# A change to a kernel

A Trainium2 kernel in raw Bass. Each change is traced through the code before it is run; then its result is given, and at the end why.

## The inputs

From the reference program:

~~~python
D_MODEL = 1024
BATCH = 1
SEQ = 256
DEPTH = 1
POOL_WIDTH = D_MODEL // 2
POOL_WINDOWS = (2, 4, 8, 16)
N_POOL_GROUPS = len(POOL_WINDOWS)
POOL_GROUP = POOL_WIDTH // N_POOL_GROUPS
N_HEADS = 8
HEAD_DIM = 64
ATTN_WIDTH = N_HEADS * HEAD_DIM
MOBA_BLOCK = 256
MOBA_TOPK = 3
Q_CHUNK = 32
D_FF = 4 * D_MODEL
N_BRANCHES = 2
IN_WIDTH = POOL_WIDTH + 3 * ATTN_WIDTH + N_BRANCHES * D_MODEL
EPS = 1e-6
NEG = -1e30
DEPTH_2 = 2
MIX_WIDTH = D_MODEL
CONV_WIDTH = MIX_WIDTH // 2
ATT_WIDTH = MIX_WIDTH - CONV_WIDTH
N_ATT_HEADS = ATT_WIDTH // HEAD_DIM
N_CONV_GROUPS = CONV_WIDTH // HEAD_DIM
CONV_K = 3
N_MEM = 256
N_XHEADS = 4
XHEAD_DIM = D_MODEL // N_XHEADS
D_FF_2 = 2816
Q_BLOCK = 128
IN_COLS = 3 * CONV_WIDTH + 3 * ATT_WIDTH + N_ATT_HEADS
SPLITS = [CONV_WIDTH, 2 * CONV_WIDTH, 3 * CONV_WIDTH,
          3 * CONV_WIDTH + ATT_WIDTH, 3 * CONV_WIDTH + 2 * ATT_WIDTH,
          3 * CONV_WIDTH + 3 * ATT_WIDTH]
_drawn_inputs = setup_inputs
def setup_inputs(seed=0):
    out = dict(first_inputs(seed))
    for name, value in second_inputs(seed + 1).items():
        if name != "x":
            out[name + "_2"] = value
    return out
def setup_inputs(seed=0):
    import zlib
    import numpy as np
    out = dict(_drawn_inputs(seed))
    spreads = {}
    factors = {'b_gate': 8.0,
     'pool_scale': 2.986,
     'norm_mix_post': 2.843,
     'norm_mlp_pre': 3.272,
     'norm_mlp_post': 3.352,
     'g_xattn_2': 7.108,
     'g_mem_2': 4.807}
    for name, (base, spread) in spreads.items():
        noise = np.random.default_rng([zlib.crc32(name.encode()), seed]).standard_normal(out[name].shape)
        drawn = base * np.exp(spread * noise) if base else spread * noise
        out[name] = __import__('jax').numpy.asarray(drawn.astype(out[name].dtype))
    for name, factor in factors.items():
        out[name] = (out[name] * factor).astype(out[name].dtype)
    return out
~~~

## The kernel

This version passes the check below. Parts that the changes do not touch are left out, as marked.

~~~python
from contextlib import ExitStack
import numpy as np
import concourse.bass as bass
from concourse import mybir
F32 = mybir.dt.float32
F32R = mybir.dt.float32r
ALU = mybir.AluOpType
ACT = mybir.ActivationFunctionType
AX = mybir.AxisListType
P = 128
D = 1024
S = 256
TOK = S // P
KT = D // P
BT = KT // 2
HEADS, DH = 8, 64
# ... lines 17 to 28 left out
TRI = 3 * P
# ... lines 30 to 39 left out
assert LAYER % RING == 0 and MID % RING == 0 and FFN % RING == 0
C_MIXPRE, C_MLPPRE, C_PSCALE, C_B1 = 0, 8, 16, 20
# ... lines 42 to 62 stand in the diff
    def __init__(self, sem, names):
        self.sem, self.names, self.at = sem, names, 0
        assert len(set(names)) == len(names), names
    def upto(self, name, layer=0):
        return layer * len(self.names) + self.names.index(name) + 1
# ... lines 68 to 73 left out
def program(nc, x, mem, stream, cols, consts, sel, poolmat, poolw, gate_bias, post_gain, final_gain, out):
    with ExitStack() as ctx:
        def sb(name, shape, dt=F32):
            return ctx.enter_context(nc.sbuf_tensor(name, shape, dt))
# ... lines 78 to 86 left out
        sT_hi, sT_lo = sb("sT_hi", [P, 8, S], F32R), sb("sT_lo", [P, 8, S], F32R)
        cst = sb("cst", [P, P + TRI + TRI + S])
        ident = cst[:, 0:P]
        negdist = cst[:, P:P + TRI]
        mask = cst[:, P + TRI:P + 2 * TRI]
        upto = cst[:, P + 2 * TRI:P + 2 * TRI + S]
        sel_r = sb("sel_r", [P, HEADS, P], F32R)
        ones = sb("ones", [P, 2])
        consts2 = sb("consts2", [P, 4, 2])
        colsA = sb("colsA", [P, C_B1 + LAYERS * L_COLS])
        colsL = sb("colsL", [P, L_COLS])
        gfin = sb("gfin", [P, D])
        scratch = sb("scratch", [P, D])
        stat = sb("stat", [P, 6, 6])
        soft = sb("soft", [P, 2, 16])
        inv_row = sb("inv_row", [P, S])
        inv_sq, inv_mem = sb("inv_sq", [P, S]), sb("inv_mem", [P, S])
# ... lines 104 to 112 stand in the diff
        qkT = sb("qkT", [P, 2, 4, S])
        Pb = sb("Pb", [P, 4, 512])
        PTb = sb("PTb", [P, 4, 512])
        cu = sb("cu", [P, 2, TOK, 512])
        zb_tok = sb("zb_tok", [P, TOK, 512])
        uT = sb("uT", [P, 4, 2 + S])
        accT = sb("accT", [P, 4, S])
        kTx = sb("kTx", [P, KT, S])
        Vx = sb("Vx", [P, TOK, D])
        q_tok, k_tok = qk_tok[:, 0], qk_tok[:, 1]
        qT, kT = qkT[:, 0], qkT[:, 1]
        zcT = cu[:, 0].rearrange("p t n -> p (t n)").rearrange("p (c n) -> p c n", c=4)
        ysum, osum = zcT[:, 0, :], zcT[:, 1, :]
        zbT = zb_tok[:, :, :].rearrange("p t n -> p (t n)").rearrange("p (c n) -> p c n", c=4)
        xqT = qkT[:, :, :, :].rearrange("p a k n -> p (a k) n")
# ... lines 128 to 134 stand in the diff
        gates[0] = kTx[:, 0:4, :].rearrange("p k n -> p (k n)").rearrange("p (t n) -> p t n", t=TOK)
        gates[1] = kTx[:, 4:8, :].rearrange("p k n -> p (k n)").rearrange("p (t n) -> p t n", t=TOK)
# ... lines 137 to 140 left out
        yT = PTb[:, 2:4, :].rearrange("p a n -> p (a n)").rearrange("p (c n) -> p c n", c=4)
# ... lines 142 to 152 left out
        ps = ctx.enter_context(nc.psum_tensor("ps", [P, 8, 512], F32))
# ... lines 154 to 156 left out
        ident_in, cst_in, cols_in, pool_in, gbias_in, mem_in, gpost_in, gfin_in, out_sem = (
            sem(n) for n in ("ident_in", "cst_in", "cols_in", "pool_in", "gbias_in", "mem_in", "gpost_in", "gfin_in", "out_sem"))
        sel_in_sbuf = sem("sel_in_sbuf")
        table_ready = sem("table_ready")
        set_ready = sem("set_ready")
# ... lines 162 to 180 left out
        b_pe, b_act, b_dve = Steps(sem("b_pe"), B1_PE), Steps(sem("b_act"), B1_ACT), Steps(sem("b_dve"), B1_DVE)
        l_pe, l_act, l_dve = Steps(sem("l_pe"), L_PE), Steps(sem("l_act"), L_ACT), Steps(sem("l_dve"), L_DVE)
# ... lines 183 to 259 left out
        def _(pe):
            def mm(bank_ap, lh, rh, start, stop):
# ... lines 262 to 268 stand in the diff
                wh = w_hi[:, slot(c), :].rearrange("p (k n) -> p k n", k=4)
                wl = w_lo[:, slot(c), :].rearrange("p (k n) -> p k n", k=4)
# ... lines 271 to 327 left out
            def flipped(r3, c, part, banks, tiles=None, half_sem=None):
# ... lines 329 to 360 left out
                else:
                    if tiles is not None:
                        pe.wait_ge(turn_lo, tiles + BT)
                    for f in range(4):
                        for k in range(4):
                            last = one(k, f)
                        if f == 1 and half_sem is not None:
# ... lines 368 to 415 left out
            def turn(src, banks, wait=None):
                for k in range(KT):
                    if wait is not None:
# ... lines 419 to 424 left out
            def scores(hp, forget):
# ... lines 426 to 430 left out
                if forget:
                    for e in range(2):
                        for t, (o0, nk) in enumerate(((0, P), (P, S))):
                            last = mm(ps[:, 4 + e, o0:o0 + nk], sel_r[:, 2 * hp + e, :], cT[:, 0:nk], False, t == 1)
                return last
            def prob_turn(hp):
                for e in range(2):
                    for b in range(3):
                        last = nc.tensor.transpose(ps[:, 4 + e, b * P:(b + 1) * P],
# ... lines 440 to 445 stand in the diff
                        last = mm(ps[e * DH:(e + 1) * DH, 7, q0:S], v_tok[:, t, h * DH:(h + 1) * DH],
                                  PTb[:, 2 * (hp % 2) + e, p0:p1], t == 0, t == 1)
                return last
            A, B, N, U = (0, 1), (2, 3), (4, 5, 6, 7), (0, 1, 2, 3)
            BB = lambda n: b_dve.upto(n)
            pe.wait_ge(set_ready, 2)
# ... lines 452 to 459 left out
            pe.wait_ge(b_act.sem, b_act.upto("p"))
            pe.wait_ge(pool_in, 48)
            for g in range(4):
                o = ps[:, 6 + g // 2, (g % 2) * S:(g % 2) * S + S]
                pm = pmat if g < 2 else pmat2
                o0 = (g % 2) * TRI
# ... lines 466 to 470 left out
            pe.wait_ge(b_dve.sem, BB("yT"))
# ... lines 472 to 475 left out
            pe.wait_ge(b_dve.sem, BB("qT"))
            wide(0, 6, 0, B)
            wide(0, 7, 1, B)
            for i in range(8):
                hp = i // 2
                if i == 2:
                    pe.wait_ge(b_act.sem, b_act.upto("v"))
                if i == 0:
                    pe.wait_ge(b_dve.sem, BB("kT"))
                if i in (4, 6):
                    pe.wait_ge(b_dve.sem, BB(f"gate{hp - 2}"))
                wide(0, 8 + i, i % 2, (A, B)[hp % 2])
                if i % 2 == 0:
                    if hp:
                        pe.wait_ge(b_dve.sem, BB(f"PT{hp - 1}"))
# ... lines 491 to 497 stand in the diff
                pe.wait_ge(b_dve.sem, BB("PT3"))
                values(3).then_inc(b_pe.sem, b_pe.one("PV3"))
            tall(0, 16, 0, 0, True, False, sT_hi, sT_lo, between=values3)
            tall(0, 17, 2, 0, False, True, sT_hi, sT_lo)
            pe.wait_ge(b_dve.sem, BB("oT_lo3"))
            tall(0, 18, 4, 4, True, False, sT_hi, sT_lo)
            tall(0, 19, 6, 4, False, True, sT_hi, sT_lo)
            turn(m_tok, (0, 1, 2, 3), wait=lambda k: pe.wait_ge(b_dve.sem, BB("mh0" if k < 4 else "mh1")))
# ... lines 506 to 531 left out
            with pe.Fori(0, 2) as r:
                for b in range(3):
                    c = c0 + 6 + 4 * b
                    up(r * 4, c, r * 3, b + 2)
# ... lines 536 to 542 stand in the diff
                    fb = l * (2 * FB)
                    f0 = which * FB
# ... lines 545 to 547 left out
                    def gate_up(r3, c, jr, j, tiles=None):
                        if tiles is not None:
# ... lines 550 to 572 left out
                def wait_act(n):
                    pe.wait_ge(l_act.sem, l_act.upto(n, l))
                def wait_dve(n):
                    pe.wait_ge(l_dve.sem, l_dve.upto(n, l))
# ... lines 577 to 587 left out
                for k in range(KT):
                    fw = w_hi[:, slot(m0 + 4), k * F_STEP:k * F_STEP + P]
                    mm(ps[:, 4, 0:S], fw, xT_hi[:, k, :], k == 0, False)
                    last = mm(ps[:, 4, 0:S], fw, xT_lo[:, k, :], False, k == KT - 1)
                last.then_inc(unit_used, 1)
                wait_dve("qT")
                wide(L3, m0 + 5, 0, A)
                wide(L3, m0 + 6, 1, A)
                wait_dve("kT")
                flipped(L3, m0 + 7, 0, B)
                flipped(L3, m0 + 8, 1, B)
                wait_dve("cT")
# ... lines 600 to 606 stand in the diff
                values(0).then_inc(l_pe.sem, l_pe.one("PV0"))
# ... lines 608 to 614 stand in the diff
                values(1).then_inc(l_pe.sem, l_pe.one("PV1"))
                scores(2, True).then_inc(l_pe.sem, l_pe.one("S2"))
                pe.wait_ge(mem_in, l * 16 + 32)
                def mem_wait(k):
# ... lines 619 to 637 stand in the diff
                values(3).then_inc(l_pe.sem, l_pe.one("PV3"))
                wait_dve("KT0")
                wide(L3, m0 + 17, 0, A)
                wide(L3, m0 + 18, 1, A)
                wait_dve("KT1")
                wide(L3, m0 + 19, 0, B)
                wide(L3, m0 + 20, 1, B)
                wait_dve("V0")
                for i, row in enumerate((ysum, osum)):
# ... lines 647 to 649 left out
                last.then_inc(l_pe.sem, l_pe.one("ssq"))
                wait_dve("ycT_lo")
                wait_dve("oT_lo3")
                tall(L3, m0 + 21, 0, 4, True, False, sT_hi, sT_lo)
                tall(L3, m0 + 22, 2, 4, False, True, sT_hi, sT_lo)
                wait_dve("ssq")
                wait_act("V1")
# ... lines 657 to 665 left out
                def x_scores(h):
                    if h == 0:
                        wait_act("xqT0")
# ... lines 669 to 711 left out
        def _(act):
            copy, square, exp = ACT.Copy, ACT.Square, ACT.Exp
            def round_unit(r3, c, width=UNIT):
                act.wait_ge(unit_landed[slot(c)], landed(r3, c))
                if not (isinstance(r3, int) and c < RING):
                    act.wait_ge(unit_used, upto_unit(r3, c - RING))
                nc.scalar.activation(w_hi[:, slot(c), 0:width], raw[:, slot(c), 0:width], copy).then_inc(unit_hi, 1)
# ... lines 719 to 728 left out
            def squares(src, tile, before):
                for t in range(TOK):
# ... lines 731 to 736 left out
                    nc.scalar.activation(out_, ap, square, accum_out=stat[:, tile, t:t + 1]).then_inc(sums, 1)
            def product_squares(i, last_unit, before):
                for q in range(4):
# ... lines 740 to 744 left out
                    nc.scalar.activation(scratch[:, 0:512], ps[:, 4 + q, :], square,
                                         accum_out=part[:, q:q + 1]).then_inc(sums, 1)
            def probs(hp):
                for e in range(2):
                    h = 2 * hp + e
                    for t, (o0, nk) in enumerate(((0, P), (P, S))):
                        pr = Pb[:, 2 * (hp % 2) + e, o0:o0 + nk]
# ... lines 752 to 759 stand in the diff
            def used(r3, c):
                act.wait_ge(unit_used, upto_unit(r3, c))
            def projected(banks, dst, tile):
                for t in range(TOK):
                    last = nc.scalar.activation(dst(t), ps[:, banks[t], :], copy, scale=rs(tile, t))
# ... lines 765 to 767 left out
            def wait_pe1(n):
                act.wait_ge(b_pe.sem, b_pe.upto(n))
            def wait_dve1(n):
                act.wait_ge(b_dve.sem, b_dve.upto(n))
            def did1(ins, n):
                ins.then_inc(b_act.sem, b_act.one(n))
            act.wait_ge(set_ready, 1)
            nc.scalar.activation(scratch[:, 0:2], ones[:], copy).then_inc(table_ready, 1)
# ... lines 776 to 778 left out
            for k in range(4):
                nc.scalar.activation(w_hi[:, 0, k * 512:(k + 1) * 512], raw[:, 0, k * 512:(k + 1) * 512],
                                     copy).then_inc(first_hi if k < 3 else unit_hi, 1)
# ... lines 782 to 795 left out
            nc.scalar.activation(sel_r[:], sel_in, copy).then_inc(sel_ready, 1)
# ... lines 797 to 800 left out
            did1(last, "ypT_hi")
# ... lines 802 to 805 left out
            did1(projected(B, lambda t: v_tok[:, t, :], T_FFN), "v")
            round_unit(0, 10)
            for hp in range(PAIRS):
# ... lines 809 to 825 stand in the diff
            round_unit(0, 22)
# ... lines 827 to 834 left out
            def sq_round(jr, j, tile):
                act.wait_ge(sq_ready, jr + j + 1)
                nc.scalar.activation(sT_hi[:, tile:tile + 4, :], sq, copy).then_inc(sq_hi, 1)
            def half_cross(r3, c, jr, j, half, b=0):
# ... lines 839 to 844 left out
                nc.scalar.activation(tiles2(up_part[:, half, :]), cross_of(b + 2 * half), copy).then_inc(half_crossed, 1)
# ... lines 846 to 874 left out
            with act.Fori(0, LAYERS) as l:
                L3 = l * (LAYER // 3)
                def wait_pe(n):
                    act.wait_ge(l_pe.sem, l_pe.upto(n, l))
                def wait_dve(n):
                    act.wait_ge(l_dve.sem, l_dve.upto(n, l))
                def did(ins, n):
                    ins.then_inc(l_act.sem, l_act.one(n))
                def ffn(which, base):
# ... lines 884 to 894 left out
                    def hid_round(jr, j, k0=0):
                        act.wait_ge(hid_ready, fb + jr + (f0 + j + 1))
                        nc.scalar.activation(sT_hi[:, k0:k0 + 2, :], hid, copy).then_inc(hid_hi, 1)
                    def gate_crossing(jr, j, b=0):
# ... lines 899 to 901 left out
                        nc.scalar.activation(gate_cross, cross_of(b), copy).then_inc(gate_crossed, 1)
                    def up_crossing(r3, c, jr, j, b=0):
# ... lines 904 to 906 left out
                        nc.scalar.activation(up_cross, cross_of(b + 2), copy).then_inc(up_crossed, 1)
# ... lines 908 to 937 left out
                act.wait_ge(b_dve.sem, b_dve.upto("postmlp"))
# ... lines 939 to 949 left out
                nc.scalar.activation(forget_cols(w_hi, m0 + 4)[:, :, 0:HEADS], forget_raw(m0 + 4), copy).then_inc(unit_hi, 1)
# ... lines 951 to 953 left out
                wait_dve("fabs")
                did(nc.scalar.activation(f_exp[0:HEADS], f_abs[0:HEADS], exp, scale=-1.0), "fexp")
                act.wait_ge(l_act.sem, l_act.upto("fexp", l))
                did(nc.scalar.activation(f_ln[0:HEADS], f_exp[0:HEADS], ACT.Ln, bias=1.0), "fln")
# ... lines 958 to 961 left out
                wait_dve("cum")
                did(nc.scalar.activation(cT[0:HEADS, :], f_cum[0:HEADS], copy), "cT_hi")
                unit(10)
# ... lines 965 to 994 stand in the diff
                    last = nc.scalar.activation(sT_hi[:, c, :], accT[:, c, :], copy, scale=colsL[:, L_CONV + c:L_CONV + c + 1])
# ... lines 996 to 1002 stand in the diff
                used(L3, m0 + 20)
                did(projected(B, lambda t: Vx[:, t, 512:1024], T_MEM), "V1")
                for i in range(23, 27):
# ... lines 1006 to 1011 stand in the diff
                did(nc.scalar.activation(xqT[:, 0:4, :], two_banks(0), copy, scale=XDH ** -0.5), "xqT0")
# ... lines 1013 to 1015 left out
                for h in range(XH):
                    wait_dve(f"xneg{h}")
                    for t in range(TOK):
                        last = nc.scalar.activation(Pb[:, h, t * S:(t + 1) * S], ps[:, h, t * S:(t + 1) * S], exp,
# ... lines 1020 to 1030 left out
            for t in range(TOK):
                act.wait_ge(res_ready, res_of(LAYERS, -1) - 1 + t)
                act.wait_ge(sums, sums_of(LAYERS, 0) - 2 + t)
                nc.scalar.activation(scratch[:], res[:, t, :], square, accum_out=stat[:, T_XAT, t:t + 1]).then_inc(sums, 1)
            act.wait_ge(fin_gain, 1)
            act.wait_ge(rstd, rstd_done(ST_LAYER + LAYERS * NST))
            nc.scalar.activation(out_tok[:, 0, :], out_tok[:, 0, :], copy, scale=rs(T_XAT, 0)).then_inc(fin_ready[0], 1)
        @block.vector
        def _(dve):
            sub, mul, add, mx = ALU.subtract, ALU.mult, ALU.add, ALU.max
# ... lines 1041 to 1045 left out
            def rest(dst, src, hi, gain=None):
                if gain is None:
                    return nc.vector.tensor_tensor(dst, src, hi.bitcast(F32), sub)
                return stt(out=dst, in0=src, scalar=gain, in1=hi.bitcast(F32), op0=mul, op1=sub)
# ... lines 1050 to 1064 left out
            def maxima(hp, bias):
                for e in range(2):
                    h = 2 * hp + e
                    for t, (o0, nk) in enumerate(((0, P), (P, S))):
                        last = nc.vector.tensor_tensor_reduce(
                            out=Pb[:, 2 * (hp % 2) + e, o0:o0 + nk], in0=ps[:, 4 + e, o0:o0 + nk],
                            in1=bias(e)[:, o0:o0 + nk], scale=-1.0, scalar=BIG, op0=add, op1=ALU.min,
                            accum_out=soft[:, 0, 8 * t + h:8 * t + h + 1])
                return last
# ... lines 1074 to 1092 stand in the diff
            def wait_act1(n):
                dve.wait_ge(b_act.sem, b_act.upto(n))
            def wait_own1(n):
                dve.wait_ge(b_dve.sem, b_dve.upto(n))
            def did1(ins, n):
                ins.then_inc(b_dve.sem, b_dve.one(n))
# ... lines 1099 to 1120 left out
            did1(nc.vector.tensor_copy(yT, two_banks(6)), "yT")
# ... lines 1122 to 1124 left out
            wait_act1("ypT_hi")
            for g in range(4):
                last = rest(sT_lo[:, g, :], two_banks(4)[:, g, :], sT_hi[:, g, :], colsA[:, C_PSCALE + g:C_PSCALE + g + 1])
            did1(last, "ypT_lo")
            rest_unit(0, 7)
            used(0, 5)
            did1(nc.vector.tensor_tensor(kT, two_banks(0), over(inv_row, 4), mul), "kT")
            rest_unit(0, 8)
            rest_unit(0, 9)
            rest_unit(0, 10)
# ... lines 1135 to 1145 stand in the diff
                    dve.wait_ge(sums, 4)
                for t in range(TOK):
                    last = stt(out=gates[hp][:, t, :], in0=ps[:, (A, B)[hp % 2][t], :], scalar=rs(T_FFN, t),
                               in1=gbias[:, hp * 512:(hp + 1) * 512], op0=mul, op1=add)
# ... lines 1150 to 1160 stand in the diff
            wait_act1("sig3")
            used(0, 17)
            for half in range(2):
                for t in range(TOK):
                    last = nc.vector.tensor_tensor(m_tok[:, t, half * 512:half * 512 + 512], gates[half][:, t, :],
                                                   ps[:, 2 * half + t, :], mul)
            did1(last, "m1")
# ... lines 1168 to 1184 left out
            def post_norm(stat_i, gain, name, before):
# ... lines 1186 to 1193 left out
                for q in range(4):
                    half, t = divmod(q, TOK)
                    r = res[:, t, half * 512:half * 512 + 512]
                    stt(out=r, in0=Pb[:, q, :], scalar=rs(T_MIX, t), in1=r, op0=mul, op1=add).then_inc(res_ready, 1)
# ... lines 1198 to 1207 left out
            def squared(jr, j):
                if j or not isinstance(jr, int):
                    dve.wait_ge(sq_lo, jr + j)
                for half in range(2):
                    dve.wait_ge(half_summed, 2 * (jr + j) + half + 1)
                    stt(out=tiles2(relu[:, half, :]), in0=tiles2(up_whole[:, half, :]), scalar=0.0, in1=inv_both, op0=mx,
                        op1=mul).then_inc(relu_ready, 1)
                dve.wait_ge(relu_ready, 2 * (jr + j + 1))
                r = relu.rearrange("p a (k n) -> p (a k) n", k=2)
                nc.vector.tensor_tensor(sq, r, r, mul).then_inc(sq_ready, 1)
            def sq_rest(jr, j, tile):
                dve.wait_ge(sq_hi, jr + j + 1)
                rest(sT_lo[:, tile:tile + 4, :], sq, sT_hi[:, tile:tile + 4, :]).then_inc(sq_lo, 1)
# ... lines 1221 to 1252 left out
            with dve.Fori(0, LAYERS) as l:
                L3 = l * (LAYER // 3)
                def wait_pe(n):
                    dve.wait_ge(l_pe.sem, l_pe.upto(n, l))
                def wait_act(n):
                    dve.wait_ge(l_act.sem, l_act.upto(n, l))
                def wait_own(n):
                    dve.wait_ge(l_dve.sem, l_dve.upto(n, l))
                def did(ins, n):
                    ins.then_inc(l_dve.sem, l_dve.one(n))
                def onto_res(i, last_unit, base, scale):
                    for q in range(4):
# ... lines 1265 to 1270 left out
                        stt(out=r, in0=ps[:, base + q, :], scalar=scale(t), in1=r, op0=mul, op1=add).then_inc(res_ready, 1)
                def ffn(which, base):
# ... lines 1273 to 1277 left out
                    def gate_in(jr, j, inv=None, b=0):
# ... lines 1279 to 1284 left out
                        nc.vector.tensor_tensor(gate_scaled, gate_sum, inv_both, mul).then_inc(gate_by_rms, 1)
                    def hidden(jr, j, b=0):
# ... lines 1287 to 1293 left out
                        stt(out=hid, in0=up_sum, scalar=0.5, in1=gate_act, op0=mul, op1=mul).then_inc(hid_ready, 1)
                    def hid_rest(jr, j, k0=0):
                        dve.wait_ge(hid_hi, fb + jr + (f0 + j + 1))
                        rest(sT_lo[:, k0:k0 + 2, :], hid, sT_hi[:, k0:k0 + 2, :]).then_inc(hid_lo, 1)
# ... lines 1298 to 1331 left out
                did(nc.vector.tensor_tensor(inv_sq[:], inv_row[:], inv_row[:], mul), "inv_sq")
# ... lines 1333 to 1342 left out
                did(nc.vector.tensor_tensor(kT, two_banks(2), over(inv_row, 4), mul), "kT")
# ... lines 1344 to 1346 left out
                did(nc.vector.tensor_tensor(f_lo[hi], ps[lo, 4, 0:S], inv_row[lo, :], mul), "f_lo")
                did(nc.vector.tensor_tensor(f_hi[hi], ps[hi, 4, 0:S], inv_row[hi, :], mul), "f_hi")
                wait_own("f_hi")
# ... lines 1350 to 1353 left out
                wait_act("fln")
                did(stt(out=f_neg[hi], in0=f_all[hi], scalar=0.0, in1=f_ln[hi], op0=ALU.min, op1=sub, reverse1=True), "logf")
                wait_own("logf")
# ... lines 1357 to 1360 left out
                wait_act("cT_hi")
                did(nc.vector.tensor_tensor(cT[lo, :], f_cum[hi], cT[hi, :].bitcast(F32), sub), "cT")
# ... lines 1363 to 1366 left out
                did(nc.vector.memset(uT[:, :, 0:2], 0.0), "pad")
                did(masked(0), "soft0")
# ... lines 1369 to 1376 stand in the diff
                wait_act("zc")
                wait_own("inv_sq")
                did(nc.vector.tensor_tensor(zcT, zcT, over(inv_sq, 4), mul), "zcs")
# ... lines 1380 to 1400 stand in the diff
                def conv(tap):
                    for c in range(4):
                        w = colsL[:, L_WCONV + 4 * tap + c:L_WCONV + 4 * tap + c + 1]
                        src = uT[:, c, tap:tap + S]
                        if tap == 0:
                            last = nc.vector.tensor_scalar(accT[:, c, :], src, w, None, mul)
                        else:
                            last = stt(out=accT[:, c, :], in0=src, scalar=w, in1=accT[:, c, :], op0=mul, op1=add)
# ... lines 1409 to 1426 stand in the diff
                did(nc.vector.tensor_tensor(zbT, zbT, over(inv_row, 4), mul), "zbs")
                wait_own("cv0")
# ... lines 1429 to 1438 stand in the diff
                did(nc.vector.tensor_tensor(accT[:, :, :], accT[:, :, :], zbT, mul), "y")
                unit(18)
                wait_act("yc_hi")
                wait_own("y")
# ... lines 1443 to 1455 stand in the diff
                did(projected(A, lambda t: Vx[:, t, 0:512], T_MEM), "V0")
                unit(21)
                unit(22)
                wait_pe("ssq")
                nc.vector.tensor_copy(stat[:, T_CONV, 0:2], ps[:, 0, 0:4:2])
                did(nc.vector.tensor_copy(stat[:, T_ATT, 0:2], ps[:, 0, 4:8:2]), "ssq")
# ... lines 1462 to 1470 left out
                wait_own("resconv")
# ... lines 1472 to 1477 left out
                did(nc.vector.tensor_scalar(xqT[:, 4:6, :], tiles_of(2), XDH ** -0.5, None, mul), "xqT1")
                used(L3, m0 + 28)
                did(nc.vector.tensor_scalar(xqT[:, 6:8, :], tiles_of(3), XDH ** -0.5, None, mul), "xqT2")
# ... lines 1481 to 1488 left out
                def x_norm(h):
# ... lines 1490 to 1492 left out
                    for t in range(TOK):
                        pr = Pb[:, h, t * S:(t + 1) * S]
# ... lines 1495 to 1516 left out
            for t in range(TOK):
                dve.wait_ge(res_ready, res_of(LAYERS, -1) - 1 + t)
                nc.vector.tensor_tensor(out_tok[:, t, :], res[:, t, :], gfin[:], mul).then_inc(fin_gain, 1)
            dve.wait_ge(fin_gain, 2)
            dve.wait_ge(rstd, rstd_done(ST_LAYER + LAYERS * NST))
            nc.vector.tensor_scalar(out_tok[:, 1, :], out_tok[:, 1, :], rs(T_XAT, 1), None, mul).then_inc(fin_ready[1], 1)
# ... lines 1523 to 1533 stand in the diff
                pool.wait_ge(rstd, rstd_done(i) - 2)
                nc.gpsimd.tensor_tensor(mean, mean, consts2[:, 2, :], ALU.add).then_inc(rstd, 1)
# ... lines 1536 to 1542 left out
            for hp in range(PAIRS):
                if hp == 1:
                    pool.wait_ge(b_pe.sem, b_pe.upto("pool_mean"))
                if hp >= 2:
                    pool.wait_ge(b_dve.sem, b_dve.upto(f"soft{hp - 2}"))
# ... lines 1548 to 1558 left out
            with pool.Fori(0, LAYERS) as l:
                pool.wait_ge(turn_lo, turns_before(l, 0))
                nc.gpsimd.tensor_copy(colsL[:], colsA[:, bass.ds(l * L_COLS + C_B1, L_COLS)]).then_inc(cols_ready, 1)
                for i, (tile, n_sum, width) in enumerate((
                        (T_FFN, 0, D), (T_MIX, 1, D), (T_ATT, None, 512), (T_CONV, None, 512), (T_XAT, 2, D), (T_FFN, 3, D))):
                    if n_sum is None:
                        pool.wait_ge(l_dve.sem, l_dve.upto("ssq", l))
# ... lines 1566 to 1611 left out
def _constants():
# ... lines 1613 to 1618 left out
    upto = ok.T[0:P, :].astype(np.float32)
# ... lines 1620 to 1661 left out
~~~

## The check

Each version is built for the chip and then run in the instruction-level simulator with its race detector on. The run must end, and the outputs must be finite and agree with the reference within bounds. A version can fail by a data race, a semaphore race, a deadlock, NaN or inf, wrong values, a read of memory that it has not written, or a refusal by the build. The simulator fills memory that was never written with NaN and refuses most reads of bytes that still belong to an earlier tile.

## Change 1, to the kernel above

~~~diff
--- before.py
+++ after.py
@@ -42,21 +42,19 @@
 L_FFN1, L_MIX, L_MEM, L_XAT, L_FFN2, L_CONV, L_ATT, L_WCONV, L_BF, L_COLS = 0, 8, 16, 24, 32, 40, 44, 48, 60, 68
 B1_PE = ["pool_mean", "pool_mix", "S0", "PT0", "PV0", "S1", "PT1", "PV1", "S2", "PT2",
          "PV2", "S3", "PT3", "PV3"]
-B1_ACT = ["p", "ypT_hi", "v", "exp0", "oT_hi0", "exp1", "oT_hi1", "exp2", "oT_hi2", "exp3",
-          "sig0", "sig1", "sig2", "sig3", "oT_hi3"]
-B1_DVE = ["yT", "qT", "ypT_lo", "kT", "soft0", "gate0", "rinv0", "pn0", "PT0", "soft1", "oT_lo0", "gate1", "rinv1", "pn1", "PT1",
-          "soft2", "oT_lo1", "gate2", "rinv2", "pn2", "PT2", "soft3", "oT_lo2", "gate3", "rinv3", "pn3", "PT3", "oT_lo3",
+B1_ACT = ["p", "ypT_hi", "v", "exp0", "R0", "exp1", "oT_hi0", "R1", "exp2", "oT_hi1", "R2", "exp3", "oT_hi2",
+          "sig0", "sig1", "sig2", "sig3", "R3", "oT_hi3"]
+B1_DVE = ["yT", "qT", "ypT_lo", "kT", "soft0", "gate0", "rinv0", "PT0", "O0", "soft1", "gate1", "rinv1", "PT1", "oT_lo0",
+          "O1", "soft2", "gate2", "rinv2", "PT2", "oT_lo1", "O2", "soft3", "gate3", "rinv3", "PT3", "oT_lo2", "O3", "oT_lo3",
           "m1", "m2q0", "m2q1", "mh0", "m2q2", "m2q3", "mh1", "postmix", "postmlp"]
 L_PE = ["S0", "PT0", "PV0", "S1", "PT1", "PV1", "S2", "PT2", "PV2", "S3", "PT3", "PV3", "ssq",
         "XQ2", "SX0", "SX1", "SX2", "PX0", "SX3", "PX1", "PX2", "PX3"]
-L_ACT = ["fexp", "fln", "v", "cT_hi", "zc", "exp0", "oT_hi0", "osq0", "exp1", "zb", "oT_hi1", "osq1", "exp2",
-         "oT_hi2", "osq2", "exp3", "yc_hi", "ysq",
-         "oT_hi3", "osq3", "V1", "xqT0", "xexp0", "xexp1", "xexp2", "xexp3", "PX2", "PX3"]
-L_DVE = ["inv_sq", "qT", "bcol", "kT", "f_lo", "f_hi", "f", "fabs", "logf", "cum", "cT", "pad", "soft0", "rinv0", "pn0", "PT0",
-         "zcs", "u", "oT_lo0", "soft1",
-         "rinv1", "pn1", "PT1", "oT_lo1", "soft2", "rinv2", "pn2", "PT2", "cv0", "KT0", "oT_lo2", "soft3", "zbs", "cv1", "rinv3",
-         "pn3", "PT3",
-         "cv2", "y", "ycT_lo", "KT1", "oT_lo3", "ysum", "osum", "V0", "ssq", "resconv", "xqT1", "xqT2",
+L_ACT = ["fexp", "fln", "v", "cT_hi", "zc", "exp0", "R0", "exp1", "oT_hi0", "zb", "R1", "exp2", "oT_hi1", "R2", "exp3", "oT_hi2",
+         "yc_hi", "ysq", "R3", "oT_hi3", "osq", "V1", "xqT0", "xexp0", "xexp1", "xexp2", "xexp3", "PX2", "PX3"]
+L_DVE = ["inv_sq", "qT", "bcol", "kT", "f_lo", "f_hi", "f", "fabs", "logf", "cum", "cT", "pad", "soft0", "rinv0", "PT0",
+         "zcs", "u", "O0", "soft1", "rinv1", "PT1", "oT_lo0", "O1", "soft2", "rinv2", "PT2", "oT_lo1", "cv0", "KT0", "O2", "soft3",
+         "zbs", "cv1", "rinv3", "PT3", "oT_lo2", "cv2", "y", "ycT_lo", "O3", "KT1", "oT_lo3", "ysum", "osum", "V0", "ssq",
+         "resconv", "xqT1", "xqT2",
          "xm0", "xneg0", "xm1", "xneg1", "xr0", "xn0", "xm2", "xneg2", "xr1", "xn1", "PX0", "xm3", "xneg3", "xr2", "xn2", "PX1",
          "xr3", "xn3"]
 class Steps:
@@ -104,9 +102,9 @@
         part = sb("part", [P, 4])
         xmax = sb("xmax", [P, 2, 8])
         rinv = sb("rinv", [P, 16])
+        pair_inv = sb("pair_inv", [P, S])
         bcol = sb("bcol", [P, 1])
         bpick = sb("bpick", [P, HEADS])
-        nlf = sb("nlf", [P, TOK, P])
         cT = sb("cT", [P, S], F32R)
         qk_tok = sb("qk_tok", [P, 2, TOK, 512])
         v_tok = sb("v_tok", [P, TOK, 512])
@@ -128,7 +126,8 @@
         mem_tok = kTx[:, :, :].rearrange("p k n -> p (k n)").rearrange("p (t n) -> p t n", t=TOK)
         f_lo, f_hi, f_all, f_abs, f_exp, f_ln, f_neg, f_cum = (
             PTb[:, i // 2, (i % 2) * S:(i % 2) * S + S] for i in range(8))
-        osq, ysq = (a.rearrange("p t n -> p (t n)").rearrange("p (c n) -> p c n", c=4) for a in (q_tok, k_tok))
+        o_pair, ysq = (a.rearrange("p t n -> p (t n)").rearrange("p (c n) -> p c n", c=4) for a in (q_tok, k_tok))
+        osq = scratch[:].rearrange("p (c n) -> p c n", c=4)
         gate_sum, gate_act, up_sum, hid = (tiles2(Pb[:, i, :]) for i in range(4))
         gate_scaled, gate_cross, up_cross = (tiles2(PTb[:, i, :]) for i in range(3))
         gates = [None] * 4
@@ -262,7 +261,7 @@
                 return nc.tensor.matmul(bank_ap, lh, rh, start=start, stop=stop)
             def warm(n):
                 for _ in range(n):
-                    mm(ps[:, 0, 0:S], nlf[:, 0, :], nlf[:, :, :].rearrange("p t n -> p (t n)"), True, True)
+                    mm(ps[:, 0, 0:S], cT[:, 0:P].bitcast(F32), cT[:].bitcast(F32), True, True)
             def wide(r3, c, part, banks, tiles=None, first=False):
                 if not first:
                     pe.wait_ge(unit_lo, upto_unit(r3, c))
@@ -440,6 +439,8 @@
                                                    Pb[:, 2 * (hp % 2) + e, b * P:(b + 1) * P], ident)
                 return last
             def values(hp):
+                for t in range(TOK):
+                    nc.tensor.transpose(ps[:, 7, S + t * P:S + (t + 1) * P], pair_inv[:, t * P:(t + 1) * P], ident)
                 for t, (q0, p0, p1) in enumerate(((0, 0, S), (P, S, TRI))):
                     for e in range(2):
                         h = 2 * hp + e
@@ -491,7 +492,7 @@
                         values(hp - 1).then_inc(b_pe.sem, b_pe.one(f"PV{hp - 1}"))
                     scores(hp, False).then_inc(b_pe.sem, b_pe.one(f"S{hp}"))
                 else:
-                    pe.wait_ge(b_dve.sem, BB(f"pn{hp}"))
+                    pe.wait_ge(b_act.sem, b_act.upto(f"exp{hp}"))
                     prob_turn(hp).then_inc(b_pe.sem, b_pe.one(f"PT{hp}"))
             pe.wait_ge(b_dve.sem, BB("gate3"))
             def values3():
@@ -536,7 +537,6 @@
                     down1(r * 4, c + 2, r * 3, b + 1, SQ_TILE[(b + 2) % 3])
             down1(0, c0 + 30, 0, 7, SQ_TILE[2], stop=True)
             warm(WARM_NORM)
-            pe.wait_ge(set_ready, 3)
             with pe.Fori(0, LAYERS) as l:
                 def ffn(which, base):
                     L3 = l * (LAYER // 3)
@@ -600,7 +600,7 @@
                 scores(0, True).then_inc(l_pe.sem, l_pe.one("S0"))
                 wait_act("v")
                 flipped(L3, m0 + 9, 0, A)
-                wait_dve("pn0")
+                wait_act("exp0")
                 prob_turn(0).then_inc(l_pe.sem, l_pe.one("PT0"))
                 flipped(L3, m0 + 10, 1, A)
                 wait_dve("PT0")
@@ -608,7 +608,7 @@
                 scores(1, True).then_inc(l_pe.sem, l_pe.one("S1"))
                 wait_act("zc")
                 flipped(L3, m0 + 11, 0, B)
-                wait_dve("pn1")
+                wait_act("exp1")
                 prob_turn(1).then_inc(l_pe.sem, l_pe.one("PT1"))
                 flipped(L3, m0 + 12, 1, B)
                 wait_dve("PT1")
@@ -619,19 +619,19 @@
                     if k == 2:
                         wait_act("zb")
                     elif k == 6:
-                        wait_dve("oT_lo1")
+                        wait_dve("O1")
                 turn(mem_tok, (6, 2, 3, 7), wait=mem_wait)
                 tl = turns_before(l, 2)
                 wait_dve("u")
                 flipped(L3, m0 + 13, 0, A, tiles=tl)
-                wait_dve("pn2")
+                wait_act("exp2")
                 prob_turn(2).then_inc(l_pe.sem, l_pe.one("PT2"))
                 flipped(L3, m0 + 14, 1, A, tiles=tl)
                 wait_dve("PT2")
                 values(2).then_inc(l_pe.sem, l_pe.one("PV2"))
                 scores(3, True).then_inc(l_pe.sem, l_pe.one("S3"))
                 flipped(L3, m0 + 15, 0, B)
-                wait_dve("pn3")
+                wait_act("exp3")
                 prob_turn(3).then_inc(l_pe.sem, l_pe.one("PT3"))
                 flipped(L3, m0 + 16, 1, B)
                 wait_dve("PT3")
@@ -752,8 +752,10 @@
                         last = nc.scalar.activation(pr, pr, exp, scale=-1.0, bias=soft[:, 0, 8 * t + h:8 * t + h + 1],
                                                     accum_out=soft[:, 1, 8 * t + h:8 * t + h + 1])
                 return last
+            def inverse_row():
+                return nc.scalar.activation(pair_inv[:], ps[:, 7, S:2 * S], copy)
             def turned_values(hp, gain):
-                return nc.scalar.activation(sT_hi[:, 4 + hp, :], ps[:, 7, 0:S], copy,
+                return nc.scalar.activation(sT_hi[:, 4 + hp, :], o_pair[:, hp, :], copy,
                                             scale=1.0 if gain is None else gain[:, hp:hp + 1])
             A, B, N, U = (0, 1), (2, 3), (4, 5, 6, 7), (0, 1, 2, 3)
             res_t = lambda t: res[:, t, :]
@@ -809,17 +811,23 @@
                 round_unit(0, 11 + 2 * hp)
                 if hp:
                     wait_pe1(f"PV{hp - 1}")
-                    did1(turned_values(hp - 1, None), f"oT_hi{hp - 1}")
+                    did1(inverse_row(), f"R{hp - 1}")
                 wait_dve1(f"soft{hp}")
                 did1(probs(hp), f"exp{hp}")
+                if hp:
+                    wait_dve1(f"O{hp - 1}")
+                    did1(turned_values(hp - 1, None), f"oT_hi{hp - 1}")
                 round_unit(0, 12 + 2 * hp)
             for i in range(4):
                 wait_dve1(f"gate{i}")
                 did1(nc.scalar.activation(gates[i], gates[i], ACT.Sigmoid), f"sig{i}")
             wait_pe1("PV3")
+            did1(inverse_row(), "R3")
+            wait_dve1("O3")
             did1(turned_values(3, None), "oT_hi3")
+            round_unit(0, 19)
+            wait_dve1("oT_lo3")
             act.dma_start(gpost, post_gain).then_inc(gpost_in, 16)
-            round_unit(0, 19)
             round_unit(0, 20)
             round_unit(0, 21)
             turn_round(BT, (0, 1, 2, 3), None)
@@ -965,30 +973,35 @@
                 used(L3, m0 + 8)
                 did(nc.scalar.activation(zcT, two_banks(2), copy), "zc")
                 unit(11)
+                def row_in(hp):
+                    wait_pe(f"PV{hp}")
+                    did(inverse_row(), f"R{hp}")
                 def values_in(hp):
-                    wait_pe(f"PV{hp}")
+                    wait_dve(f"O{hp}")
                     did(turned_values(hp, colsL[:, L_ATT:L_ATT + 4]), f"oT_hi{hp}")
-                    did(nc.scalar.activation(osq[:, hp, :], ps[:, 7, 0:S], square), f"osq{hp}")
                 wait_dve("soft0")
                 did(probs(0), "exp0")
                 unit(12)
                 unit(13)
-                values_in(0)
+                row_in(0)
                 wait_dve("soft1")
                 did(probs(1), "exp1")
+                values_in(0)
                 unit(14)
                 used(L3, m0 + 12)
                 did(nc.scalar.activation(zbT, two_banks(2), copy), "zb")
-                values_in(1)
+                row_in(1)
                 turn_round(turns_before(l, 2), (6, 2, 3, 7), colsL[:, L_MEM:L_MEM + KT])
                 wait_dve("soft2")
                 did(probs(2), "exp2")
+                values_in(1)
                 unit(15)
                 unit(16)
                 unit(17)
-                values_in(2)
+                row_in(2)
                 wait_dve("soft3")
                 did(probs(3), "exp3")
+                values_in(2)
                 unit(18)
                 wait_dve("y")
                 for c in range(4):
@@ -996,7 +1009,9 @@
                 did(last, "yc_hi")
                 did(nc.scalar.activation(ysq, accT[:, :, :], square), "ysq")
                 unit(19)
+                row_in(3)
                 values_in(3)
+                did(nc.scalar.activation(osq, o_pair, square), "osq")
                 unit(20)
                 unit(21)
                 unit(22)
@@ -1006,6 +1021,7 @@
                     unit(i)
                 turn_round(turns_before(l, 3), N, colsL[:, L_XAT:L_XAT + KT])
                 unit(27)
+                wait_dve("osum")
                 squares(res_t, T_XAT, sums_of(l, 2) - 2)
                 unit(28)
                 used(L3, m0 + 26)
@@ -1074,19 +1090,15 @@
             def pair(ap, hp):
                 return ap.rearrange("p (t h) -> p t h", t=2)[:, :, 2 * hp:2 * hp + 2]
             def inverse_sums(hp):
-                return nc.vector.reciprocal(pair(rinv[:], hp), pair(soft[:, 1, :], hp))
-            def divided(hp):
-                for e in range(2):
-                    for t, (o0, nk) in enumerate(((0, P), (P, S))):
-                        pr = Pb[:, 2 * (hp % 2) + e, o0:o0 + nk]
-                        h = 8 * t + 2 * hp + e
-                        last = nc.vector.tensor_scalar(pr, pr, rinv[:, h:h + 1], None, mul)
-                return last
+                dst = pair_inv[:].rearrange("p (t e d) -> p t e d", t=2, e=2)
+                return nc.vector.reciprocal(dst, pair(soft[:, 1, :], hp).unsqueeze(3).to_broadcast([P, 2, 2, DH]))
             def probs_T(hp):
                 a = 2 * (hp % 2)
                 return nc.vector.tensor_copy(PTb[:, a:a + 2, 0:TRI], ps[:, 4:6, 0:TRI])
+            def values_out(hp):
+                return nc.vector.tensor_tensor(o_pair[:, hp, :], ps[:, 7, 0:S], pair_inv[:], mul)
             def values_rest(hp, gain):
-                return rest(sT_lo[:, 4 + hp, :], ps[:, 7, 0:S], sT_hi[:, 4 + hp, :], None if gain is None else gain[:, hp:hp + 1])
+                return rest(sT_lo[:, 4 + hp, :], o_pair[:, hp, :], sT_hi[:, 4 + hp, :], None if gain is None else gain[:, hp:hp + 1])
             A, B, N, U = (0, 1), (2, 3), (4, 5, 6, 7), (0, 1, 2, 3)
             def wait_pe1(n):
                 dve.wait_ge(b_pe.sem, b_pe.upto(n))
@@ -1135,11 +1147,11 @@
             dve.wait_ge(gbias_in, 16)
             for hp in range(PAIRS):
                 wait_pe1(f"S{hp}")
+                if hp:
+                    wait_act1(f"R{hp - 1}")
+                    did1(values_out(hp - 1), f"O{hp - 1}")
                 dve.wait_ge(alibi_ready, hp + 1)
                 did1(maxima(hp, lambda e: alibi[hp % 2][:, e * TRI:(e + 1) * TRI]), f"soft{hp}")
-                if hp:
-                    wait_act1(f"oT_hi{hp - 1}")
-                    did1(values_rest(hp - 1, None), f"oT_lo{hp - 1}")
                 rest_unit(0, 11 + 2 * hp)
                 used(0, 9 + 2 * hp)
                 if hp == 0:
@@ -1150,11 +1162,14 @@
                 did1(last, f"gate{hp}")
                 wait_act1(f"exp{hp}")
                 did1(inverse_sums(hp), f"rinv{hp}")
-                wait_own1(f"rinv{hp}")
-                did1(divided(hp), f"pn{hp}")
                 wait_pe1(f"PT{hp}")
                 did1(probs_T(hp), f"PT{hp}")
+                if hp:
+                    wait_act1(f"oT_hi{hp - 1}")
+                    did1(values_rest(hp - 1, None), f"oT_lo{hp - 1}")
                 rest_unit(0, 12 + 2 * hp)
+            wait_act1("R3")
+            did1(values_out(3), "O3")
             wait_act1("oT_hi3")
             did1(values_rest(3, None), "oT_lo3")
             rest_unit(0, 19)
@@ -1369,8 +1384,6 @@
                 unit(11)
                 wait_act("exp0")
                 did(inverse_sums(0), "rinv0")
-                wait_own("rinv0")
-                did(divided(0), "pn0")
                 wait_pe("PT0")
                 did(probs_T(0), "PT0")
                 unit(12)
@@ -1380,21 +1393,21 @@
                 used(L3, m0 + 10)
                 wait_own("zcs")
                 did(nc.vector.tensor_tensor(uT[:, :, 2:2 + S], two_banks(0), zcT, mul), "u")
-                wait_act("osq0")
+                wait_act("R0")
                 wait_pe("S1")
-                did(values_rest(0, colsL[:, L_ATT:L_ATT + 4]), "oT_lo0")
+                did(values_out(0), "O0")
                 did(masked(1), "soft1")
                 unit(13)
                 wait_act("exp1")
                 did(inverse_sums(1), "rinv1")
-                wait_own("rinv1")
-                did(divided(1), "pn1")
                 wait_pe("PT1")
                 did(probs_T(1), "PT1")
+                wait_act("oT_hi0")
+                did(values_rest(0, colsL[:, L_ATT:L_ATT + 4]), "oT_lo0")
                 unit(14)
-                wait_act("osq1")
+                wait_act("R1")
                 wait_pe("S2")
-                did(values_rest(1, colsL[:, L_ATT:L_ATT + 4]), "oT_lo1")
+                did(values_out(1), "O1")
                 did(masked(2), "soft2")
                 turn_rest(turns_before(l, 2), (6, 2, 3, 7), colsL[:, L_MEM:L_MEM + KT])
                 unit(15)
@@ -1409,18 +1422,18 @@
                     return last
                 wait_act("exp2")
                 did(inverse_sums(2), "rinv2")
-                wait_own("rinv2")
-                did(divided(2), "pn2")
                 wait_pe("PT2")
                 did(probs_T(2), "PT2")
+                wait_act("oT_hi1")
+                did(values_rest(1, colsL[:, L_ATT:L_ATT + 4]), "oT_lo1")
                 unit(16)
                 wait_own("u")
                 did(conv(0), "cv0")
                 used(L3, m0 + 14)
                 did(nc.vector.tensor_tensor(kTx[:, 0:4, :], two_banks(0), over(inv_mem, 4), mul), "KT0")
-                wait_act("osq2")
+                wait_act("R2")
                 wait_pe("S3")
-                did(values_rest(2, colsL[:, L_ATT:L_ATT + 4]), "oT_lo2")
+                did(values_out(2), "O2")
                 did(masked(3), "soft3")
                 unit(17)
                 wait_act("zb")
@@ -1429,10 +1442,10 @@
                 did(conv(1), "cv1")
                 wait_act("exp3")
                 did(inverse_sums(3), "rinv3")
-                wait_own("rinv3")
-                did(divided(3), "pn3")
                 wait_pe("PT3")
                 did(probs_T(3), "PT3")
+                wait_act("oT_hi2")
+                did(values_rest(2, colsL[:, L_ATT:L_ATT + 4]), "oT_lo2")
                 wait_own("cv1")
                 did(conv(2), "cv2")
                 wait_own("cv2")
@@ -1443,13 +1456,16 @@
                 for c in range(4):
                     last = rest(sT_lo[:, c, :], accT[:, c, :], sT_hi[:, c, :], colsL[:, L_CONV + c:L_CONV + c + 1])
                 did(last, "ycT_lo")
+                wait_act("R3")
+                did(values_out(3), "O3")
                 used(L3, m0 + 16)
                 did(nc.vector.tensor_tensor(kTx[:, 4:8, :], two_banks(2), over(inv_mem, 4), mul), "KT1")
                 unit(19)
-                wait_act("osq3")
+                wait_act("oT_hi3")
                 did(values_rest(3, colsL[:, L_ATT:L_ATT + 4]), "oT_lo3")
                 wait_act("ysq")
                 did(nc.vector.tensor_reduce(ysum, ysq.rearrange("p c n -> p n c"), AX.X, add), "ysum")
+                wait_act("osq")
                 did(nc.vector.tensor_reduce(osum, osq.rearrange("p c n -> p n c"), AX.X, add), "osum")
                 unit(20)
                 used(L3, m0 + 18)
@@ -1523,11 +1539,10 @@
         @block.gpsimd
         def _(pool):
             nc.gpsimd.memset(ones[:], 1.0).then_inc(set_ready, 1)
-            nc.gpsimd.memset(nlf[:], 0.0).then_inc(set_ready, 1)
             nc.gpsimd.memset(cT[:].bitcast(F32), 0.0).then_inc(set_ready, 1)
             for i, value in enumerate((1.0 / D, 2.0 / D, EPS, -0.5)):
                 nc.gpsimd.memset(consts2[:, i, :], value).then_inc(set_ready, 1)
-            pool.wait_ge(set_ready, 7)
+            pool.wait_ge(set_ready, 6)
             def statistic(i, tile, width):
                 total, mean, inv = (stat[:, tile, 2 * i_:2 * i_ + 2] for i_ in range(3))
                 nc.gpsimd.tensor_tensor(mean, total, consts2[:, 0 if width == D else 1, :], ALU.mult).then_inc(rstd, 1)
~~~

### Trace

1. Hunks in order.
   - Name lists: `pn*` and `osq0..3` go; `R*`, `O*` and one `osq` come; `oT_*` entries move.
   - Buffers: `pair_inv` [128,256] replaces `nlf` [128,2,128]; `o_pair` is `q_tok`; `osq` is `scratch`.
   - PE: `warm` reads `cT`; `values` adds two transposes into `ps[:,7,S:2S]`; `prob_turn` waits on `exp*`; the mem turn waits on `O1`; the `set_ready` 3 wait goes.
   - ACT: `inverse_row`, `turned_values` from `o_pair`, the gpost DMA later, a wait on `osum`.
   - DVE: wide `inverse_sums`, `values_out`, later `values_rest`, no `divided`.
   - Pool: one memset less, `set_ready` 6.

2. Does each wait number fit the issue order?
   - B1_ACT: hp=0 gives exp0; hp=1 gives R0, exp1, oT_hi0; hp=3 gives R2, exp3, oT_hi2; then sig0..3, R3, oT_hi3. This equals the list.
   - B1_DVE: soft0, gate0, rinv0, PT0; then O0, soft1, gate1, rinv1, PT1, oT_lo0; the end is PT3, oT_lo2, O3, oT_lo3. Equal.
   - L_ACT: exp0, R0, exp1, oT_hi0, zb, R1, exp2, oT_hi1, R2, exp3, oT_hi2, yc_hi, ysq, R3, oT_hi3, osq, V1. Equal.
   - L_DVE: soft0, rinv0, PT0, zcs, u, O0, soft1, rinv1, PT1, oT_lo0, O1, soft2, rinv2, PT2, oT_lo1, cv0, KT0, O2, soft3, zbs, cv1, rinv3, PT3, oT_lo2, cv2, y, ycT_lo, O3, KT1, oT_lo3, ysum, osum, V0. Equal.

3. `set_ready`: ones gives 1, `cT` 2, the four consts 3 to 6. `pe.wait_ge(set_ready, 2)` now covers exactly the `cT` memset, so the removed wait for 3 is subsumed. `pool.wait_ge(set_ready, 6)` is the total. ACT's wait for 1 still means ones.

4. Can `warm` read `cT` while it is rewritten? ACT's `cT_hi` follows `wait_dve("cum")`, which depends on the forget matmuls of that layer, later on PE than any warm ahead of them. A warm placed after `wait_dve("cT")` precedes the next layer's write in the same way. The Trainium skill's tensor engine page states that matmuls complete in program order. The bytes beyond the 8 head rows are the memset zeros, so no NaN enters.

5. Shape of `inverse_sums`. `pair` gives [128,2,2] at `8*t + 2*hp + e`; unsqueezed and broadcast it is [128,2,2,64], the shape of dst, columns `t*128 + e*64 + d`. Transposing tile t places the inverse for query q of tile t on row `e*64 + d`, column `S + t*128 + q`. Value outputs have head e on rows `e*64..`, queries on columns 0..255. The product is the right normalisation, since each query's inverse is the same for every key.

6. Does starting the value group spoil the transposed half of bank 7? The first matmuls for e=0 and e=1 carry start over columns 0..255. The Trainium skill's PSUM page says `first_mm` clears bits over the whole bank and its quadrants but leaves unwritten data. Columns 256..511 are only read afterwards. At t=1 the matmul accumulates columns 128..255, whose bits t=0 set; no transpose comes between. The values stand.

7. Who owns `pair_inv`? DVE writes it at `rinv{hp}`; PE reads after `PT{hp}`, a later count on the same DVE semaphore. ACT overwrites after `PV{hp}`; DVE reads after `R{hp}`. For hp=0 to 1 in the layer, `rinv1` follows `O0` on DVE, and `O0` followed `R0`, so the ACT write is complete. The same chain holds at hp=3: `PT3`, `PV3`, `R3`, `O3`; the next layer's `rinv0` comes long after `O3`.

8. Bank 7 between engines. ACT's R read ends before DVE's O read because of `wait_act("R0")`. PE's next `values(hp+1)` waits for `PT{hp+1}`, listed after `O{hp}`. The mem turn reaches bank 7 at k=6, behind `O1`; `values(2)` waits for `PT2`, which DVE issues after `turn_rest`. `tall` to banks 4..7 waits for `oT_lo3`, after `O3`. No two engines meet there.

9. Removed `pn` waits. `prob_turn` needs the finished exponentials and free banks 4 and 5: `exp{hp}` waited for `soft{hp}`, whose reads of those banks are complete. `Pb` is no longer changed by DVE between exp and transpose. Reuse at hp+2 follows DVE's earlier wait on PE's `PT{hp}`. In B1 the gate banks retain their explicit wait `gate{hp - 2}`.

10. Is there a cycle? Layer, hp=0: exp0, PE PT0, DVE PT0, PV0, R0, O0, soft1, exp1, oT_hi0, oT_lo0. DVE's wait on oT_hi0 comes after it has given O0 and soft1, all that ACT needs.
    - Middle: R1 precedes ACT's `turn_round`; PE at k=6 needs O1, which needs R1 and S2, both already issued. ACT then waits for soft2, issued ahead of `turn_rest`.
    - Last: ysq, unit 19, PV3, R3, O3, oT_hi3, oT_lo3, and osq ahead of osum. DVE's KT1 needs only unit 16 used, ahead of PV3.
    - B1: S1 follows values(0), and R0 follows PV0. At the tail O3 gives oT_hi3, then oT_lo3; ACT's round 19 comes before its wait on oT_lo3. No edge runs back.

11. `o_pair` lifetime. ACT reads pair hp after `O{hp}`, and DVE reads it for the low part after `oT_hi{hp}`. `osq` reads all four after O3; osum waits for osq before the next layer can write. In the layer `q_tok` already held squares after PV0, so it was free there. In B1 its other aliases, and the address of `gpost`, are in left-out lines. The gpost DMA waits for `oT_lo3`, which itself followed `oT_hi3`, so every o_pair read is over even if they overlap.

12. `scratch` as `osq`: 4×256 = 1024 columns fit. Between `osq` and `wait_dve("osum")` ACT runs units, V1 and `turn_round`; the next printed scratch writer there is `squares(res_t, T_XAT, ...)`, after the wait. osum depends on nothing after it on ACT, so that wait cannot hang.

13. Operands: `values_out` has one PSUM input and one SBUF input on DVE, output SBUF; the transposes go fp32 to fp32 in PSUM; ACT reads PSUM. `values_rest` now has two SBUF inputs, both starting at partition 0. Space: 1 KiB per partition added and 1 KiB removed.

14. Nothing followed to a failure. The riskiest new access is ACT overwriting `pair_inv` while PE and DVE also use it; `wait_pe(f"PV{hp}")` and the DVE wait on `R{hp}` close it. What remains open is an unseen B1 alias of `q_tok`. The forecast is a pass.

Verdict before the run: it passes the check (chance of passing: 82 in 100).

### Result

The version passed the check.

## Why change 1 passed

A near version failed with a data race:

~~~text
RaceCondition: Single-core race (core 0)
WRITE(qk_tok) without proper synchronization with prior op READ(qk_tok) which is Activation instruction #74, but this WRITE is only synchronized with Activation instructions through #73. The current op is SDMA packets on HWDGE queue of Activation (qActDynamicHW) engines 0,1,2,3,4,5,6,7,8,9,10,11,12,13,14,15 (#2 on engine 0).
Prior Instruction I-4481 : ACT Activation wait:S[b_dve]>=27 out=[dt.float32r@sT_hi_set+1792:[[2048, 128], [1, 256]]] in=[dt.float32@qk_tok_set+768:[[2048, 128], [1, 256]], 0, 1, 0] func=ActivationFunctionType.Copy  update:S[b_act]++1
[cut]
~~~

From that version to this one:

~~~diff
--- before.py
+++ after.py
@@ -826,6 +826,7 @@
             wait_dve1("O3")
             did1(turned_values(3, None), "oT_hi3")
+            round_unit(0, 19)
+            wait_dve1("oT_lo3")
             act.dma_start(gpost, post_gain).then_inc(gpost_in, 16)
-            round_unit(0, 19)
             round_unit(0, 20)
             round_unit(0, 21)
~~~

It could most easily have broken at `act.dma_start(gpost, post_gain)`. The change makes `q_tok`, a half of `qk_tok`, hold `o_pair`, so `turned_values(3, None)` reads `o_pair[:, 3, :]` just before the DMA. The near version's message shows that this DMA writes `qk_tok`: its prior read is `qk_tok_set+768` (3 × 256) into `sT_hi_set+1792` (7 × 256), waiting `S[b_dve]>=27`, which is `O3` in `B1_DVE`. That is Activation #74, and the DMA was synchronised only through #73.

The rule: a DMA issued on ACT's queue is not ordered behind the completion of the activation before it. The message states this for the pair; the Trainium skill's PSUM page says the sequencer waits only for dispatch of earlier instructions.

Here `wait_dve1("oT_lo3")` (count 28) stands before the DMA. DVE runs `wait_act1("oT_hi3")` before `values_rest(3, None)`, so count 28 means that both the ACT read and the DVE read of `o_pair` are complete. `round_unit(0, 19)` stands ahead of the new wait and needs nothing from the DMA.

Before the change `turned_values` and `values_rest` read `ps[:, 7, 0:S]`, not `q_tok`, so the old place of the DMA had no such reader.

On a chip. No chip run of this version is shown, and a pass in the simulator leaves that open.

The trace in hindsight. The forecast was right. Step 11 decided it: it traced `oT_hi3` to `oT_lo3` to the gpost DMA and closed the possible overlap without seeing the alias, which the message confirms.

One false step, 4: "bytes beyond the 8 head rows are the memset zeros". DVE also writes `cT[lo, :]`, after ACT has written `cT[0:HEADS, :]`; the verdict is untouched.

Step 4's warm placements inside the layer, step 11's other `q_tok` aliases and step 12's scratch writers (the bodies of `unit` and `turn_round`, and any other view of `scratch`) rest on left-out lines. The pass settles, in the simulator, the open doubt of step 14. The counts of steps 2, 3, 5, 12 and 13 recount correctly.

To carry over. When a change gives a buffer a new last compute reader, list every DMA that later writes an alias of it, and check that a wait or an explicit drain covers that reader's completion, even if the reader precedes the DMA on the same queue.
